# A change to a kernel

A Trainium2 kernel in raw Bass. Each change is traced through the code before it is run; then its result is given, and at the end why.

## The inputs

From the reference program:

~~~python
D_MODEL = 1024
BATCH = 1
SEQ = 256
DEPTH = 2
BLOCK = 128
EPS = 1e-6
NEG = -1e30
MLA_HEADS = 8
MLA_Q_RANK = 256
MLA_KV_RANK = 128
MLA_NOPE = 64
MLA_ROPE = 32
MLA_V = 64
MLA_WIDTH = MLA_HEADS * MLA_V
ROPE_THETA = 10000.0
SWA_HEADS = 8
SWA_KV_HEADS = 2
SWA_GROUP = SWA_HEADS // SWA_KV_HEADS
SWA_HEAD_DIM = 64
SWA_WINDOW = 128
SWA_WIDTH = SWA_HEADS * SWA_HEAD_DIM
SWA_KV_WIDTH = SWA_KV_HEADS * SWA_HEAD_DIM
DIFF_HEADS = 4
DIFF_HEAD_DIM = 64
DIFF_WIDTH = DIFF_HEADS * 2 * DIFF_HEAD_DIM
REL_BUCKETS = 32
REL_MAX_DIST = 128
REL_HEADS = SWA_HEADS + DIFF_HEADS
N_BRANCH = 3
IN_SPLITS = (MLA_Q_RANK, MLA_KV_RANK, MLA_ROPE, MLA_WIDTH,
             SWA_WIDTH, SWA_KV_WIDTH, SWA_KV_WIDTH, SWA_WIDTH,
             DIFF_WIDTH, DIFF_WIDTH, DIFF_WIDTH, DIFF_WIDTH,
             N_BRANCH * D_MODEL)
IN_COLS = sum(IN_SPLITS)
N_EVEN = (DEPTH + 1) // 2
N_ODD = DEPTH // 2
LRU_WIDTH = D_MODEL // 2
LRU_BLOCKS = 8
LRU_BLOCK = LRU_WIDTH // LRU_BLOCKS
TOP_K = 2
def setup_inputs(seed=0):
    out = dict(first_inputs(seed))
    for name, value in second_inputs(seed + 1).items():
        if name != "x":
            out[name + "_2"] = value
    return out
def setup_inputs(seed=0):
    import zlib
    import numpy as np
    out = dict(_drawn_inputs(seed))
    spreads = {}
    factors = {'g_q': 4.65,
     'sink': 8.0,
     'norm_mix_2': 2.936,
     'norm_ffn_2': 2.77,
     'norm_final_2': 8.11,
     'ev_ga_b_2': 8.0,
     'ev_gx_b_2': 8.0,
     'ev_f_b_2': 15.131,
     'od_gate_b_2': 5.156,
     'od_head_norm_2': 4.667}
    for name, (base, spread) in spreads.items():
        noise = np.random.default_rng([zlib.crc32(name.encode()), seed]).standard_normal(out[name].shape)
        drawn = base * np.exp(spread * noise) if base else spread * noise
        out[name] = __import__('jax').numpy.asarray(drawn.astype(out[name].dtype))
    for name, factor in factors.items():
        out[name] = (out[name] * factor).astype(out[name].dtype)
    return out
~~~

## The kernel

This version passes the check below. Parts that the changes do not touch are left out, as marked.

~~~python
from contextlib import ExitStack
import numpy as np
import concourse.bass as bass
from concourse import mybir
F32 = mybir.dt.float32
F32R = mybir.dt.float32r
I32 = mybir.dt.int32
U32 = mybir.dt.uint32
ALU = mybir.AluOpType
ACT = mybir.ActivationFunctionType
AX_X = mybir.AxisListType.X
P = 128
# ... lines 13 to 44 left out
    before = (j < i)
    flip = np.eye(P)[::-1]
# ... lines 47 to 53 left out
        self.known, self.counts = known, {}
    def tick(self, sem, *step, by=1):
        self.counts[sem.name] = self.counts.get(sem.name, 0) + by
        self.counts[(sem.name, *step)] = self.counts[sem.name]
        return by
    def when(self, sem, *step):
        return self.known.get((sem.name, *step), 1)
def two_blocks(nc, A, C, out, known):
    _, S, D = A["x"].shape
    L = A["w_in"].shape[0]
    KD, NT = D // P, S // P
    FF = A["ev_ffn_w1_2"].shape[2]
    NE, _, FE = A["od_exp_w1_2"].shape[1:]
    SLOT, RING = 2176, 6
    ticks = Ticks(known)
    tick, when = ticks.tick, ticks.when
# ... lines 70 to 80 left out
    def sem(name):
        return ctx.enter_context(nc.semaphore(name))
    x = sb("x", KD, S)
    h = sb("h", KD, S)
    BLK = 512
    EHALF, ERING = KD * BLK // 2, 14
    POOL = EHALF * ERING
    pool = ctx.enter_context(nc.sbuf_tensor("pool", [P, POOL], F32))[:, :]
    taken = [0]
    def place(*shape):
        n = int(np.prod(shape))
        t = pool[:, taken[0]:taken[0] + n]
        taken[0] += n
        assert taken[0] <= POOL, taken[0]
        return split(t, *shape)
    expert_ring = pool
# ... lines 97 to 99 left out
    small = sb("small", 512)
    ones_sb = sb("ones", P)
# ... lines 102 to 110 left out
    tmp = sb("tmp", 2, S, within=dense)
    dense.close()
    w_hi = [sb(f"w_hi{i}", EHALF, dt=F32R) for i in range(3)]
    w_lo = [sb(f"w_lo{i}", EHALF, dt=F32R) for i in range(3)]
# ... lines 115 to 124 left out
    before, iota = mean[256], mean[128]
    flat = place(3 * KD * S)
    gates = split(flat, 24, S)
    table_up, lines = split(flat[:, 0:12 * 384], 12, 384), flat[:, 4608:5120]
    flip, onehot_sb, window_sb = flat[:, 5120:5248], flat[0:32, 5248:5760], None
    table = place(12, 384)
# ... lines 131 to 133 left out
    cq = split(cq_flat, 3, S)
# ... lines 135 to 148 left out
    taken[0] = 0
# ... lines 150 to 157 left out
    mixed = place(8, S)
    lru_w = place(2, 4, HEAD)
# ... lines 160 to 166 stand in the diff
    gstate = place(4, S)
    chunkmask, restart = place(P), place(S)
# ... lines 169 to 174 stand in the diff
    bank = [ctx.enter_context(nc.psum_tensor(f"bank{i}", [P, 512], F32))[:, :] for i in range(8)]
    vec_at, rows = {}, []
# ... lines 177 to 182 left out
    NA = rows[-1][3]
# ... lines 184 to 188 left out
    def vec(name, i, n=1):
        a = vec_at[name] + i
        return vecs[:, a:a + n]
    cursor = [0]
    def few(n):
        cursor[0] += n
# ... lines 195 to 201 stand in the diff
    lamv, lamp, lame = split(few(4 * L), 4, L), few(2 * L), few(2 * L)
    nlam, gsub = few(L), few(L)
# ... lines 204 to 213 left out
    loaded_rows, loaded_bias, loaded_tables = sem("loaded_rows"), sem("loaded_bias"), sem("loaded_tables")
# ... lines 215 to 217 left out
    lines_out, table_in = sem("lines_out"), sem("table_in")
    slot_loaded = [sem(f"slot_loaded{i}") for i in range(RING)]
    consts_set, rows_ready = sem("consts_set"), sem("rows_ready")
    psum_ready = sem("psum_ready")
    act_step, dve_step = sem("act_step"), sem("dve_step")
# ... lines 223 to 228 stand in the diff
    scored, exp_ready, prob_ready = sem("scored"), sem("exp_ready"), sem("prob_ready")
# ... lines 230 to 242 left out
    stream = []
    where = {}
    loaded_at = []
    def item(key, src, shape=None, copies=None):
        n = len(stream)
        where[key] = n
        shape = shape or tuple(src.shape[1:])
        assert int(np.prod(shape)) <= SLOT
        at = (n % RING) * SLOT
        tile = split(ring[:, at:at + int(np.prod(shape))], *shape)
        copies = copies(tile) if copies else [(tile, src)]
        stream.append((tile, copies))
        loaded_at.append((loaded_at[n - RING] if n >= RING else 0) + 16 * len(copies))
# ... lines 256 to 264 stand in the diff
                 ("vc1", 3488, 3744), ("zc", 3744, 4000), ("zc1", 4000, 4256)]
        for key, a, b in edges:
            if key == "qb":
                for i in range(2):
                    src = cols("w_in", l, a, b)
# ... lines 270 to 279 left out
            if key == "za1":
# ... lines 281 to 285 left out
                item(("ukv", l), None, (2, 512), lambda tile: [
# ... lines 287 to 292 stand in the diff
                item(("wo" + b, l, i), cols(name, l, 512 * i, 512 * i + 512))
        for i in range(4):
            item(("out", l, i), cols("w_out", l, 256 * i, 256 * i + 256))
    for key, a, b in (("xr", 0, 256), ("xr1", 256, 512), ("yr", 512, 768), ("yr1", 768, 1024), ("qf", 1024, 1280),
                      ("qf1", 1280, 1536), ("kf", 1536, 1792), ("kf1", 1792, 2048), ("vf", 2048, 2304),
                      ("vf1", 2304, 2568)):
        item((key,), cols("ev_w_in_2", 0, a, b))
    for i in range(4):
        item(("evout", i), cols("ev_w_out_2", 0, 256 * i, 256 * i + 256))
    for i in range(FF // 256):
# ... lines 303 to 311 stand in the diff
    item(("router",), cols("od_router_2", 0, 0, NE))
    written, freed_at = {}, {}
    def wrote(*key):
        tick(psum_ready, *key)
        return 1
    def psum(eng, *key):
        eng.wait_ge(psum_ready, when(psum_ready, *key))
        return bank[known.get(("bank", *key), 0)]
    def units(l):
        return [("a", l, i, True) for i in range(8)] + [("b", l, i, True) for i in range(8)] + \
               [("c", l, i, i % 2 == 1) for i in range(8)]
# ... lines 323 to 338 left out
            halves += [(2, blk - 1, 0), (2, blk - 1, 1)]
# ... lines 340 to 345 stand in the diff
            if q == nth[3, n, 1] + 2:
# ... lines 347 to 356 left out
    scratch = nc.dram_tensor("scratch", (12, 512), F32, kind="Internal").ap()
    block = ctx.enter_context(nc.Block())
    @block.tensor
    def _(pe):
# ... lines 361 to 363 left out
        def claim(group, key, freed_by, *step):
            n = order[group][turn[group] % 4]
            turn[group] += 1
            if n in busy:
                pe.wait_ge(busy[n][0], busy[n][1])
            busy[n] = (freed_by, when(freed_by, *step))
            ticks.counts[("bank", *key)] = n
            return bank[n]
        def take(*key):
            n = where[key]
# ... lines 374 to 383 stand in the diff
        def mean_square(key, n, scale, tile=sq, first=0):
            b = claim("gemm", ("ms", *key), rstd_ready, *key)
            for k in range(n):
# ... lines 387 to 396 stand in the diff
                for k in range(K):
                    m = nc.tensor.matmul(b[:, t * width:(t + 1) * width], src[:, k, t * P:t * P + P],
                                         slot[:, k, a:a + width], start=(k == 0), stop=(k == K - 1))
            m.then_inc(psum_ready, wrote(*key))
# ... lines 401 to 414 left out
        nc.tensor.matmul(b[0:12, :], rel_bias_sb, onehot_sb, start=True, stop=True)\
            .then_inc(psum_ready, wrote("lines"))
        pe.wait_ge(consts_set, when(consts_set, "ones"))
        pe.wait_ge(const_ready, when(const_ready, "lamp"))
# ... lines 419 to 430 stand in the diff
            if br == "a":
                pe.wait_ge(rope_ready, when(rope_ready, "k", l))
                pe.wait_ge(rope_ready, when(rope_ready, "q", l, i // 4))
                pe.wait_ge(proj_ready, when(proj_ready, "kn", l, i // 2))
# ... lines 435 to 469 left out
        def values(u):
# ... lines 471 to 488 left out
            m.then_inc(psum_ready, wrote("o", br, l, i))
        def run_units(us, between):
            for n, u in enumerate(us):
                scores(u)
# ... lines 493 to 520 stand in the diff
            chunk(("kr", l), "gemm", proj_ready, ("kr", l), KD, lambda k: w[:, k, P:2 * P], lambda k: h[:, k])
# ... lines 522 to 570 left out
            def gate_share(n):
                if n % 2 == 0:
                    slot[0] = take("gcols", l, n // 2)
                chunk(("gcols", l, n), "gemm", tanh_ready, ("gcols", l, n), KD,
# ... lines 575 to 582 stand in the diff
                nc.tensor.matmul(b[:, 0:S], mean[128], subsq[:, i], start=True, stop=True)\
                    .then_inc(psum_ready, wrote("ms", "sub", l, i))
# ... lines 585 to 598 left out
            for i in range(4):
                w = take("out", l, i)
# ... lines 601 to 618 stand in the diff
                release(name + "1" * j)
        pe.wait_ge(loaded_block2, when(loaded_block2, "all"))
# ... lines 621 to 633 left out
        for i in range(4):
# ... lines 635 to 641 stand in the diff
# ... lines 642 to 644 left out
        def down(w, hd, j, last=False):
# ... lines 646 to 652 left out
        def up(i):
            w1, w3 = take("f1", i), take("f3", i)
            for j in range(2):
# ... lines 656 to 661 stand in the diff
            release("f1", i)
            release("f3", i)
        up(0)
        for i in range(NF):
# ... lines 666 to 668 left out
            for j in range(2):
                pe.wait_ge(hidden_ready, when(hidden_ready, "ffn", i, j))
                m = down(w, hidden[:, (2 * i + j) % 4], j, last=(i == NF - 1 and j == 1))
            m.then_inc(psum_ready, wrote("down", i))
# ... lines 673 to 696 stand in the diff
            for t in range(NT):
                m = nc.tensor.transpose(b[:, P * t:P * t + P], kstate[:, hd, P * t:P * t + P], ident)
            m.then_inc(psum_ready, wrote("kst", hd))
            pe.wait_ge(gla_act, when(gla_act, "kst", hd))
            o2 = [claim("attn", ("go", hd, e), gla_act, "o", hd, e) for e in range(2)]
            for t in range(NT):
                tok = slice(P * t, P * t + P)
# ... lines 704 to 709 stand in the diff
                                     gscore[:, t], start=True, stop=False, skip_group_check=True)
                for q in range(2):
# ... lines 712 to 720 left out
                    if n < CHUNKS - 1:
                        r = slice(64 * q, 64 * q + 64)
                        b = claim("gemm", ("gst", hd, n), gstate_ready, hd, n)
                        nc.tensor.matmul(b[:, 0:S], kstate_t[r, hd, t], gv[r, t, S * hd:S * hd + S],
                                         start=True, stop=True).then_inc(psum_ready, wrote("gst", hd, n))
# ... lines 726 to 728 left out
        for i in range(4):
# ... lines 730 to 740 stand in the diff
        release("router")
        for name, src, ready in (("h", h, None), ("x", x, None)):
# ... lines 743 to 783 left out
        m.then_inc(item_products, tick(item_products, by=max(span(item_products), 1)))
# ... lines 785 to 852 left out
    def _(act):
        def fetch(s, dst, src, **how):
            act.dma_start(dst, src, **how).then_inc(s, tick(s, by=16))
        for dst, ap, n, end in rows:
# ... lines 857 to 870 left out
        for dst, name in ((rot, "rot"), (cos, "cos"), (sin, "sin")):
            fetch(loaded_tables, dst, C[name])
        ticks.counts[("loaded_tables", "all")] = ticks.counts["loaded_tables"]
# ... lines 874 to 883 stand in the diff
        act.wait_ge(loaded_tables, when(loaded_tables, "all"))
        def squares(key, n, src, ready):
            for k in range(n):
                act.wait_ge(*ready(k))
                nc.scalar.activation(sq[:, k], src[:, k], ACT.Square).then_inc(sq_ready, tick(sq_ready, *key, k))
# ... lines 889 to 892 left out
        def copy_out(key, dst, n=S):
            b = psum(act, *key)
            nc.scalar.activation(dst, b[0:dst.shape[0], 0:n], ACT.Copy).then_inc(proj_ready, tick(proj_ready, *key))
        def half_tanh(key, dst):
            b = psum(act, *key)
            nc.scalar.activation(dst, b[:, 0:S], ACT.Tanh, scale=0.5).then_inc(tanh_ready, tick(tanh_ready, *key))
# ... lines 899 to 926 left out
        def run_units(us, between):
            for n, u in enumerate(us):
                exps(u)
                between(n)
# ... lines 931 to 940 stand in the diff
# ... lines 941 to 965 left out
            for j in range(2):
                b = psum(act, "vc", l, j)
                nc.scalar.activation(vc[:, :, 256 * j:256 * j + 256], b.rearrange("p (t n) -> p t n", t=NT), ACT.Copy)\
# ... lines 969 to 975 stand in the diff
                b = psum(act, "out", l, c)
# ... lines 977 to 993 left out
        for name, dst in (("yr", yr), ("qf", qf), ("kf", kf)):
# ... lines 995 to 1031 left out
        act.wait_ge(psum_ready, when(psum_ready, "ms", "mix", 1))
# ... lines 1033 to 1035 left out
        ticks.counts[("loaded_gla", "all")] = ticks.counts["loaded_gla"]
# ... lines 1037 to 1049 stand in the diff
                .then_inc(gla_act, tick(gla_act, "glog", c))
# ... lines 1051 to 1054 left out
        for hd in range(4):
# ... lines 1056 to 1060 left out
            for n in range(CHUNKS):
# ... lines 1062 to 1071 stand in the diff
                    .then_inc(sq_ready, tick(sq_ready, "gla", hd, e))
                nc.scalar.activation(go[:, 2 * hd + e], b[:, 0:S], ACT.Copy).then_inc(gla_act, tick(gla_act, "o", hd, e))
# ... lines 1074 to 1080 left out
        for name, dst in (("h", h_tok), ("x", acc)):
# ... lines 1082 to 1095 left out
        m.then_inc(item_scalar, tick(item_scalar, by=max(span(item_scalar), 1)))
# ... lines 1097 to 1099 left out
        def copy_results(sem, wait, *step):
# ... lines 1101 to 1103 left out
            m.then_inc(sem, tick(sem, *step))
        with act.Fori(0, count) as i:
            for q, (w, blk, half) in enumerate(halves):
# ... lines 1107 to 1113 stand in the diff
                for step, n in after(q):
# ... lines 1115 to 1140 left out
    def _(dve):
        V = nc.vector
        def link(m):
            m.then_inc(dve_step, tick(dve_step))
            dve.wait_ge(dve_step, ticks.counts["dve_step"])
# ... lines 1146 to 1151 left out
        for t in range(NT):
            for g in range(2):
                b = psum(dve, "xT", t, g)
                V.tensor_copy(x[:, 4 * g:4 * g + 4, P * t:P * t + P], b.rearrange("p (c n) -> p c n", n=P))\
# ... lines 1156 to 1161 stand in the diff
            .then_inc(const_ready, tick(const_ready, "lines"))
        for l in range(L):
            for j in range(2):
# ... lines 1165 to 1183 stand in the diff
            V.reciprocal(rstd[:, slot], rstd[:, slot])\
# ... lines 1185 to 1187 left out
        def gate(name, dst, *key):
            dve.wait_ge(tanh_ready, when(tanh_ready, name, *key))
            V.scalar_tensor_tensor(dst, dst, 1.0, bank_of(name, *key)[:, 0:S], ALU.add, ALU.mult)\
                .then_inc(z_ready, tick(z_ready, name, *key))
# ... lines 1192 to 1232 left out
        def output(u):
# ... lines 1234 to 1240 left out
                m = V.tensor_copy(mixed[r, 4 + c], b[r, 0:S])
# ... lines 1242 to 1257 stand in the diff
            r = inverse_root("pre", l)
# ... lines 1259 to 1283 left out
            for c in range(4):
# ... lines 1285 to 1291 stand in the diff
                link(V.scalar_tensor_tensor(o["c"][:, c], o["c"][:, c], gsub[:, l:l + 1], r, ALU.mult, ALU.mult))
                V.scalar_tensor_tensor(o["c"][:, c], o["c"][:, c], 0.5, z["c"][:, c], ALU.mult, ALU.mult)\
                    .then_inc(o_ready, tick(o_ready, "c", l, c))
            for n, br in enumerate("abc"):
                for c in range(KD):
                    b = psum(dve, "wo" + br, l, c)
                    dst = h[:, c] if br == "a" else tmp[:, c % 2]
# ... lines 1299 to 1312 left out
        def normed(key, weights):
            r = inverse_root(*key)
            for k in range(KD):
                V.scalar_tensor_tensor(h[:, k], x[:, k], weights(k), r, ALU.mult, ALU.mult)\
                    .then_inc(h_ready, tick(h_ready, *key, k))
# ... lines 1318 to 1393 left out
        for n in range(2 * NF):
# ... lines 1395 to 1398 left out
            V.tensor_tensor(hidden[:, n % 4], silu[:, n % 4], bank_of("up", i, j)[:, S:2 * S], ALU.mult)\
                .then_inc(hidden_ready, tick(hidden_ready, "ffn", i, j))
        def add_sums(name, *key):
            dve.wait_ge(psum_ready, when(psum_ready, *key))
            for c in range(KD):
                V.tensor_tensor(x[:, c], bank[4 + c // 2][:, S * (c % 2):S * (c % 2) + S], x[:, c], ALU.add)\
# ... lines 1405 to 1412 stand in the diff
        V.tensor_scalar(kintra, kintra, 1.0, None, ALU.add).then_inc(gla_dve, tick(gla_dve, "one"))
# ... lines 1414 to 1417 left out
        for hd in range(4):
# ... lines 1419 to 1421 left out
        for hd in range(4):
# ... lines 1423 to 1427 left out
        for hd in range(4):
            for n in range(CHUNKS):
                if n % 2 == 0:
# ... lines 1431 to 1436 stand in the diff
                if n == 0:
                    m = V.tensor_copy(gstate[:, hd], b[:, 0:S])
                else:
                    dve.wait_ge(gstate_ready, when(gstate_ready, hd, n - 1))
# ... lines 1441 to 1446 stand in the diff
                c = 2 * hd + e
# ... lines 1448 to 1518 left out
        m.then_inc(item_vector, tick(item_vector, by=max(span(item_vector), 1)))
# ... lines 1520 to 1525 left out
            V.tensor_tensor(a, bank[(2, 3, 6, 7)[r]], a, ALU.add).then_inc(sem, tick(sem, "add", r))
# ... lines 1527 to 1533 stand in the diff
# ... lines 1534 to 1572 left out
# ... lines 1573 to 1595 stand in the diff
# ... lines 1596 to 1621 left out
def kernel(**inputs):
# ... lines 1623 to 1627 left out
    for _ in range(3):
        nc = bacc.Bacc("TRN2", target_bir_lowering=False, num_devices=1)
        A = {n: nc.dram_tensor(f"in_{n}", a.shape, mybir.dt.from_np(a.dtype), kind="ExternalInput").ap()
# ... lines 1631 to 1637 left out
~~~

## The check

Each version is built for the chip and then run in the instruction-level simulator with its race detector on. The run must end, and the outputs must be finite and agree with the reference within bounds. A version can fail by a data race, a semaphore race, a deadlock, NaN or inf, wrong values, a read of memory that it has not written, or a refusal by the build. The simulator fills memory that was never written with NaN and refuses most reads of bytes that still belong to an earlier tile.

## Change 1, to the kernel above

~~~diff
--- before.py
+++ after.py
@@ -160,7 +160,6 @@
     taken[0] = 0
     gq, gk, glog = place(4, S), place(4, S), place(4, S)
     gv = place(NT, 1024)
-    gz, go = place(8, S), place(8, S)
     qdec, kintra, kstate = place(4, S), place(4, S), place(4, S)
     kstate_t = place(4, NT, P)
     gscore = place(2, P)
@@ -169,6 +168,11 @@
     w2lr = place(512)
     lr = place(S)
     decay = place(4, 4)
+    ERING_FIRST = 8
+    assert taken[0] <= (ERING_FIRST - 2) * EHALF
+    taken[0] = (ERING_FIRST - 2) * EHALF
+    gz, go = place(8, S), place(8, S)
+    assert taken[0] <= ERING_FIRST * EHALF
     taken[0] = 0
     hidden = place(4, S)
     silu = place(4, S)
@@ -195,7 +199,7 @@
         assert cursor[0] <= 512
         return small[:, cursor[0] - n:cursor[0]]
     c_act, c_t = few(8), few(8)
-    mod, gain, gpost = few(24), few(8), few(8)
+    modsum, mod, gain, gpost = few(24), few(24), few(8), few(8)
     sink = few(L * 8)
     rel_bias_sb = few(12)[0:32, :]
     iota8 = few(8)
@@ -223,6 +227,7 @@
     x_ready, h_ready, sq_ready, rstd_ready = sem("x_ready"), sem("h_ready"), sem("sq_ready"), sem("rstd_ready")
     lame_ready, root_ready = sem("lame_ready"), sem("root_ready")
     vecs_ready, mod_ready, const_ready = sem("vecs_ready"), sem("mod_ready"), sem("const_ready")
+    ada_ready, modsum_ready, table_ready = sem("ada_ready"), sem("modsum_ready"), sem("table_ready")
     proj_ready = sem("proj_ready")
     tanh_ready = sem("tanh_ready")
     z_ready, cn_ready, rope_ready = sem("z_ready"), sem("cn_ready"), sem("rope_ready")
@@ -256,9 +261,12 @@
     def cols(name, l, a, b, k=None):
         w = A[name][l]
         return w.rearrange("(k p) n -> p k n", p=P)[:, :, a:b]
+    ADA_ORDER, ADA_VECTOR = (0, 4, 1, 5, 2, 3), 4
     for l in range(L):
-        for i in range(12):
-            item(("ada", l, i), cols("w_ada", l, 256 * i, 256 * i + 256))
+        if l == 0:
+            for i in ADA_ORDER:
+                for j in (2 * i, 2 * i + 1):
+                    item(("ada", l, j), cols("w_ada", l, 256 * j, 256 * j + 256))
         edges = [("cq", 0, 256), ("ckv", 256, 416), ("za", 416, 672), ("za1", 672, 928), ("qb", 928, 1440),
                  ("kvb", 1440, 1696), ("zb", 1696, 1952), ("zb1", 1952, 2208), ("qc", 2208, 2464),
                  ("qc1", 2464, 2720), ("kc", 2720, 2976), ("kc1", 2976, 3232), ("vc", 3232, 3488),
@@ -287,6 +295,9 @@
                     (tile[:, j].rearrange("p (h d) -> p h d", h=8), ukv[:, :, HEAD * j:HEAD * j + HEAD])
                     for j in range(2)])
         for i in range(12):
+            if i % 2 == 0 and l + 1 < L:
+                for j in (i, i + 1):
+                    item(("ada", l + 1, j), cols("w_ada", l + 1, 256 * j, 256 * j + 256))
             item(("gcols", l, i), cols("w_in", l, 4256 + 256 * i, 4512 + 256 * i))
         for b, name in (("a", "w_o_mla"), ("b", "w_o_swa"), ("c", "w_o_diff")):
             for i in range(2):
@@ -303,9 +314,9 @@
         item(("f1", i), cols("ev_ffn_w1_2", 0, 256 * i, 256 * i + 256))
         item(("f3", i), cols("ev_ffn_w3_2", 0, 256 * i, 256 * i + 256))
         item(("f2", i), A["ev_ffn_w2_2"][0][256 * i:256 * i + 256].rearrange("(k p) n -> p k n", p=P))
-    for key, a, b in (("gq", 0, 256), ("gq1", 256, 512), ("gk", 512, 768), ("gk1", 768, 1024), ("gv", 1024, 1280),
+    for key, a, b in (("gq", 0, 256), ("gq1", 256, 512), ("gk", 512, 768), ("gk1", 768, 1024), ("lr", 3072, 3088), ("gv", 1024, 1280),
                       ("gv1", 1280, 1536), ("gv2", 1536, 1792), ("gv3", 1792, 2048), ("gg", 2048, 2304),
-                      ("gg1", 2304, 2560), ("gg2", 2560, 2816), ("gg3", 2816, 3088)):
+                      ("gg1", 2304, 2560), ("gg2", 2560, 2816), ("gg3", 2816, 3072)):
         item((key,), cols("od_w_in_2", 0, a, b))
     for i in range(4):
         item(("odout", i), cols("od_w_out_2", 0, 256 * i, 256 * i + 256))
@@ -340,6 +351,9 @@
     NH = len(halves)
     assert NH % 3 == 0 and NH % ERING == 0
     nth = {hf: q for q, hf in enumerate(halves)}
+    def ring_slot(q):
+        n = (q + ERING_FIRST) % ERING
+        return expert_ring[:, EHALF * n:EHALF * n + EHALF]
     def after(q):
         steps = []
         for n in range(NBLK):
@@ -374,10 +388,12 @@
             pe.wait_ge(slot_loaded[n % RING], loaded_at[n])
             return stream[n][0]
         def release(*key):
-            freed_at[where[key]] = ticks.counts["psum_ready"]
-        def chunk(key, group, freed_by, step, K, left, right, cols=S, rows=P, base=0):
+            freed_at[where[key]] = (psum_ready, ticks.counts["psum_ready"])
+        def chunk(key, group, freed_by, step, K, left, right, cols=S, rows=P, base=0, fresh=None):
             b = claim(group, key, freed_by, *step)
             for k in range(K):
+                if fresh:
+                    pe.wait_ge(h_ready, when(h_ready, *fresh, k))
                 m = nc.tensor.matmul(b[base:base + rows, 0:cols], left(k), right(k), start=(k == 0), stop=(k == K - 1))
             m.then_inc(psum_ready, wrote(*key))
             return b
@@ -387,10 +403,10 @@
                 pe.wait_ge(sq_ready, when(sq_ready, *key, k))
                 m = nc.tensor.matmul(b[:, 0:S], mean[scale], tile[:, first + k], start=(k == 0), stop=(k == n - 1))
             m.then_inc(psum_ready, wrote("ms", *key))
-        def project(slot, key, n, freed_by, src=h, K=KD, first=0):
+        def project(slot, key, n, freed_by, src=h, K=KD, first=0, fresh=None):
             for m in range(n):
                 chunk((*key, first + m), "gemm", freed_by, (*key, first + m), K,
-                      lambda k: slot[:, k, P * m:P * m + P], lambda k: src[:, k])
+                      lambda k: slot[:, k, P * m:P * m + P], lambda k: src[:, k], fresh=fresh if m == 0 else None)
         def project_tokens(slot, key, width, freed_by, src=h, K=KD, a=0):
             b = claim("gemm", key, freed_by, *key)
             for t in range(NT):
@@ -419,12 +435,6 @@
         b = claim("gemm", ("lams",), lame_ready, "lame")
         nc.tensor.matmul(b[:, 0:2 * L], ones_sb[0:HEAD, 0:P], lamp[0:HEAD, :], start=True, stop=True)\
             .then_inc(psum_ready, wrote("lams"))
-        pe.wait_ge(table_in, when(table_in, "all"))
-        pe.wait_ge(loaded_tables, when(loaded_tables, "all"))
-        for i in range(12):
-            b = claim("gemm", ("table", i), const_ready, "table", i)
-            nc.tensor.matmul(b[:, 0:384], flip, table_up[:, i], start=True, stop=True)\
-                .then_inc(psum_ready, wrote("table", i))
         def scores(u):
             br, l, i, _ = u
             b = claim("attn", ("s", br, l, i), *((exp_ready, "exp", br, l, i) if br == "a" else (scored, br, l, i)))
@@ -493,28 +503,44 @@
                 between(n)
                 if n > 0 and us[n - 1][3]:
                     turn_probs(us[n - 1])
-                    if n > 1:
-                        pass
                     values(us[n - 1])
             turn_probs(us[-1])
             values(us[-1])
         pe.wait_ge(vecs_ready, when(vecs_ready, "c_act"))
+        def modulation(l, i):
+            b = claim("gemm", ("mod", l, i), modsum_ready, l, i)
+            pe.wait_ge(ada_ready, when(ada_ready, l, i))
+            for a in range(2):
+                for j in range(2):
+                    m = nc.tensor.matmul(b[:, 2 * a + j:2 * a + j + 1], tmp[:, a, P * j:P * j + P], ones_sb[:, 0:1],
+                                         start=True, stop=True)
+            m.then_inc(psum_ready, wrote("mod", l, i))
         for l in range(L):
-            b = claim("gemm", ("mod", l), mod_ready, "mod", l)
-            for i in range(12):
-                w = take("ada", l, i)
-                for j in range(2):
-                    for k in range(KD):
-                        m = nc.tensor.matmul(b[:, 2 * i + j:2 * i + j + 1], w[:, k, P * j:P * j + P],
-                                             c_act[:, k:k + 1], start=(k == 0), stop=(k == KD - 1))
-                m.then_inc(psum_ready, wrote("mod", l, i))
-                release("ada", l, i)
-            ticks.counts[("psum_ready", "mod", l)] = ticks.counts["psum_ready"]
+            if l == 0:
+                for i in ADA_ORDER:
+                    if i < ADA_VECTOR:
+                        modulation(l, i)
+                    else:
+                        b = claim("gemm", ("mod", l, i), modsum_ready, l, i)
+                        for a in range(2):
+                            w = take("ada", l, 2 * i + a)
+                            for j in range(2):
+                                for k in range(KD):
+                                    m = nc.tensor.matmul(b[:, 2 * a + j:2 * a + j + 1], w[:, k, P * j:P * j + P],
+                                                         c_act[:, k:k + 1], start=(k == 0), stop=(k == KD - 1))
+                        m.then_inc(psum_ready, wrote("mod", l, i))
+                        for a in range(2):
+                            release("ada", l, 2 * i + a)
             mean_square(("pre", l), KD, 1024)
-            for k in range(KD):
-                pe.wait_ge(h_ready, when(h_ready, "pre", l, k))
+            if l == 0:
+                pe.wait_ge(table_in, when(table_in, "all"))
+                pe.wait_ge(loaded_tables, when(loaded_tables, "all"))
+                for i in range(12):
+                    b = claim("gemm", ("table", i), table_ready, "table", i)
+                    nc.tensor.matmul(b[:, 0:384], flip, table_up[:, i], start=True, stop=True)\
+                        .then_inc(psum_ready, wrote("table", i))
             w = take("cq", l)
-            project(w, ("cq", l), 2, proj_ready)
+            project(w, ("cq", l), 2, proj_ready, fresh=("pre", l))
             release("cq", l)
             w = take("ckv", l)
             project(w, ("ckv", l), 1, proj_ready)
@@ -575,8 +601,12 @@
                       lambda k: slot[0][:, k, P * (n % 2):P * (n % 2) + P], lambda k: h[:, k])
                 if n % 2:
                     release("gcols", l, n // 2)
+                if n % 4 == 1 and n > 4 and l + 1 < L:
+                    modulation(l + 1, n // 4 - 1)
             slot = [None]
             run_units(units(l), gate_share)
+            if l + 1 < L:
+                modulation(l + 1, 5)
             for i in range(4):
                 b = claim("gemm", ("ms", "sub", l, i), rstd_ready, "sub", l, i)
                 pe.wait_ge(sq_ready, when(sq_ready, "sub", l, i, 0))
@@ -601,18 +631,15 @@
                 project(w, ("out", l), 2, yo_ready, first=2 * i)
                 release("out", l, i)
             mean_square(("post", l), KD, 1024)
-        def normed(key):
-            mean_square(key, KD, 1024)
-            for k in range(KD):
-                pe.wait_ge(h_ready, when(h_ready, *key, k))
-        normed(("mix", 0))
+        mean_square(("mix", 0), KD, 1024)
         for name in ("xr", "yr", "qf", "kf", "vf"):
             for j in range(2):
                 w = take(name + "1" * j)
                 if name == "vf":
                     project_tokens(w, ("vf", j), 256, proj_ready)
                 else:
-                    project(w, (name,), 2, proj_ready, first=2 * j)
+                    project(w, (name,), 2, proj_ready, first=2 * j,
+                            fresh=("mix", 0) if (name, j) == ("xr", 0) else None)
                 if name == "vf" and j == 1:
                     chunk(("flog",), "gemm", clog_ready, ("flog",), KD, lambda k: w[:, k, 256:264],
                           lambda k: h[:, k], rows=8)
@@ -635,7 +662,7 @@
             w = take("evout", i)
             project(w, ("evout",), 2, x_ready, first=2 * i, src=mixed)
             release("evout", i)
-        normed(("ffn", 0))
+        mean_square(("ffn", 0), KD, 1024)
         def clear_sums():
             for n in range(4):
                 if 4 + n in busy:
@@ -656,6 +683,8 @@
                 b = claim("gemm", ("up", i, j), hidden_ready, "ffn", i, j)
                 for a, w in enumerate((w1, w3)):
                     for k in range(KD):
+                        if i == j == a == 0:
+                            pe.wait_ge(h_ready, when(h_ready, "ffn", 0, k))
                         m = nc.tensor.matmul(b[:, S * a:S * a + S], w[:, k, P * j:P * j + P], h[:, k],
                                              start=(k == 0), stop=(k == KD - 1))
                 m.then_inc(psum_ready, wrote("up", i, j))
@@ -673,24 +702,34 @@
             release("f2", i)
         for n in range(4):
             busy[4 + n] = (x_ready, when(x_ready, "ffn", 2 * n + 1))
-        normed(("mix", 1))
-        for name, n in (("gq", 2), ("gk", 2), ("gv", 4), ("gg", 4)):
-            for j in range(n):
-                key = name + ["", "1", "2", "3"][j]
-                w = take(key)
-                if name == "gv":
-                    project_tokens(w, ("gv", j), 256, proj_ready)
-                else:
-                    project(w, (name,), 2, z_ready if name == "gg" else proj_ready, first=2 * j)
-                if key == "gg3":
-                    chunk(("lr",), "gemm", proj_ready, ("lr",), KD, lambda k: w[:, k, 256:272], lambda k: h[:, k],
-                          rows=16)
-                release(key)
+        mean_square(("mix", 1), KD, 1024)
+        for name in ("gq", "gk"):
+            for j in range(2):
+                w = take(name + "1" * j)
+                project(w, (name,), 2, proj_ready, first=2 * j, fresh=("mix", 1) if (name, j) == ("gq", 0) else None)
+                release(name + "1" * j)
+        w = take("lr")
+        chunk(("lr",), "gemm", proj_ready, ("lr",), KD, lambda k: w[:, k], lambda k: h[:, k], rows=16)
+        release("lr")
+        w = take("gv")
+        project_tokens(w, ("gv", 0), 256, proj_ready)
+        release("gv")
         pe.wait_ge(proj_ready, when(proj_ready, "lr"))
         pe.wait_ge(loaded_gla, when(loaded_gla, "all"))
         for c in range(4):
             chunk(("glog", c), "gemm", gla_act, ("glog", c), 1, lambda k: w2lr[0:16, P * c:P * c + P],
                   lambda k: lr[0:16, :])
+        for j in range(1, 4):
+            w = take("gv" + str(j))
+            project_tokens(w, ("gv", j), 256, proj_ready)
+            release("gv" + str(j))
+        def output_gate(hd, e):
+            key = "gg" + ["", "1", "2", "3"][hd]
+            w = take(key)
+            chunk(("gg", 2 * hd + e), "gemm", z_ready, ("gg", 2 * hd + e), KD,
+                  lambda k: w[:, k, P * e:P * e + P], lambda k: h[:, k])
+            if e:
+                release(key)
         for hd in range(4):
             pe.wait_ge(gla_dve, when(gla_dve, "kstate", hd))
             b = claim("gemm", ("kst", hd), gla_act, "kst", hd)
@@ -704,6 +743,7 @@
                 b = claim("gemm", ("gs", hd, t), gscore_ready, hd, t)
                 nc.tensor.matmul(b[:, 0:P], kintra[:, hd, tok], qdec[:, hd, tok], start=True, stop=True)\
                     .then_inc(psum_ready, wrote("gs", hd, t))
+                output_gate(hd, t)
                 pe.wait_ge(gscore_ready, when(gscore_ready, hd, t))
                 for e in range(2):
                     nc.tensor.matmul(o2[e][:, tok], gv[:, t, S * hd + P * e:S * hd + P * e + P],
@@ -730,11 +770,13 @@
             w = take("odout", i)
             project(w, ("odout",), 2, x_ready, first=2 * i, src=go)
             release("odout", i)
-        normed(("ffn", 1))
+        mean_square(("ffn", 1), KD, 1024)
         w = take("router")
         b = claim("gemm", ("logits",), route_ready, "logits")
         for t in range(NT):
             for k in range(KD):
+                if t == 0:
+                    pe.wait_ge(h_ready, when(h_ready, "ffn", 1, k))
                 m = nc.tensor.matmul(b[:, 8 * t:8 * t + 8], h[:, k, P * t:P * t + P], w[:, k], start=(k == 0),
                                      stop=(k == KD - 1))
         m.then_inc(psum_ready, wrote("logits"))
@@ -874,10 +916,10 @@
         act.wait_ge(consts_set, when(consts_set, "eps"))
         act.wait_ge(vecs_ready, when(vecs_ready, "all"))
         nc.scalar.activation(c_t, vec("c", 0, 8), ACT.Tanh, scale=0.5).then_inc(act_step, tick(act_step, "c"))
+        act.wait_ge(const_ready, when(const_ready, "lines"))
+        act.dma_start(scratch, lines[0:12, :]).then_inc(lines_out, tick(lines_out, "all", by=16))
         b = psum(act, "lams")
         nc.scalar.activation(lame, b[:, 0:2 * L], ACT.Exp).then_inc(lame_ready, tick(lame_ready, "lame"))
-        act.wait_ge(const_ready, when(const_ready, "lines"))
-        act.dma_start(scratch, lines[0:12, :]).then_inc(lines_out, tick(lines_out, "all", by=16))
         act.wait_ge(lines_out, when(lines_out, "all"))
         shifted = bass.AP(tensor=scratch.tensor, offset=0, ap=[[1, P], [512, 12], [1, 384]])
         act.dma_start(table_up, shifted).then_inc(table_in, tick(table_in, "all", by=16))
@@ -931,10 +973,28 @@
                 if n > 0 and us[n - 1][3]:
                     turned_out(us[n - 1])
             turned_out(us[-1])
+        def modulation(l, i):
+            b = psum(act, "mod", l, i)
+            if l > 0:
+                act.wait_ge(mod_ready, when(mod_ready, "mod", l - 1))
+            nc.scalar.activation(modsum[:, 4 * i:4 * i + 4], b[:, 0:4], ACT.Copy)\
+                .then_inc(modsum_ready, tick(modsum_ready, l, i))
+        def gate_share(l, n):
+            half_tanh(("gcols", l, n), gates[:, n])
+            if n % 4 == 1 and n > 4 and l + 1 < L:
+                modulation(l + 1, n // 4 - 1)
         for l in range(L):
             squares(("pre", l), KD, x, lambda k: (x_ready, when(x_ready, "in", NT - 1, 1) if l == 0 else
                                                   when(x_ready, "l", l - 1, k)))
+            if l == 0:
+                for i in ADA_ORDER:
+                    modulation(l, i)
             root("pre", l)
+            if l == 0:
+                for i in range(12):
+                    b = psum(act, "table", i)
+                    nc.scalar.activation(table[:, i], b[:, 0:384], ACT.Copy)\
+                        .then_inc(table_ready, tick(table_ready, "table", i))
             for c, key in enumerate((("cq", l, 0), ("cq", l, 1), ("ckv", l, 0))):
                 b = psum(act, *key)
                 name = ("q", l, c) if c < 2 else ("kv", l, 0)
@@ -969,7 +1029,9 @@
                     .then_inc(proj_ready, tick(proj_ready, "vc", l, j))
             for c in range(4):
                 half_tanh(("zc", l, c), z["c"][:, c])
-            run_units(units(l), lambda n: half_tanh(("gcols", l, n), gates[:, n]))
+            run_units(units(l), lambda n: gate_share(l, n))
+            if l + 1 < L:
+                modulation(l + 1, 5)
             for c in range(4):
                 root("sub", l, c, slot=c)
             for c in range(KD):
@@ -1037,13 +1099,12 @@
         for name, dst in (("gq", gq), ("gk", gk)):
             for c in range(4):
                 copy_out((name, c), dst[:, c])
-        for j in range(4):
+        copy_out(("lr",), lr[0:16, :])
+        def values_out(j):
             b = psum(act, "gv", j)
             nc.scalar.activation(gv[:, :, 256 * j:256 * j + 256], b.rearrange("p (t n) -> p t n", t=NT), ACT.Copy)\
                 .then_inc(proj_ready, tick(proj_ready, "gv", j))
-        for c in range(KD):
-            half_tanh(("gg", c), gz[:, c])
-        copy_out(("lr",), lr[0:16, :])
+        values_out(0)
         for c in range(4):
             b = psum(act, "glog", c)
             nc.scalar.activation(glog[:, c], b[:, 0:S], ACT.Identity, bias=vec("od_gate_b_2", c))\
@@ -1062,10 +1123,14 @@
                 nc.scalar.activation(kstate[:, hd, 64 * n:64 * n + 64], glog[:, hd, 64 * n:64 * n + 64], ACT.Exp,
                                      scale=-1.0, bias=glog[:, hd, 64 * n + 63:64 * n + 64])\
                     .then_inc(gla_act, tick(gla_act, "es", hd))
+        for j in range(1, 4):
+            values_out(j)
         for hd in range(4):
             b = psum(act, "kst", hd)
             nc.scalar.activation(kstate_t[:, hd].rearrange("p a b -> p (a b)"), b[:, 0:S], ACT.Copy)\
                 .then_inc(gla_act, tick(gla_act, "kst", hd))
+            for e in range(2):
+                half_tanh(("gg", 2 * hd + e), gz[:, 2 * hd + e])
             for e in range(2):
                 b = psum(act, "go", hd, e)
                 nc.scalar.activation(sq[:, 2 * hd + e], b[:, 0:S], ACT.Square)\
@@ -1107,7 +1172,7 @@
                 act.wait_ge(expert_loaded[q % ERING], i * (16 * NH // ERING) + 16 * (q // ERING + 1))
                 act.wait_ge(item_products, at(item_products, i, "half", q - 3) if q >= 3 else
                             at(item_products, i, "half", q - 3 + NH, items=-1))
-                nc.scalar.activation(w_hi[q % 3], expert_ring[:, EHALF * (q % ERING):EHALF * (q % ERING + 1)], ACT.Copy)\
+                nc.scalar.activation(w_hi[q % 3], ring_slot(q), ACT.Copy)\
                     .then_inc(item_scalar, tick(item_scalar, "hi", q))
                 if q == 1:
                     copy_results(item_scalar, (item_products, at(item_products, i, "half", NH - 1, items=-1)), "y")
@@ -1156,6 +1221,33 @@
                     .then_inc(x_ready, tick(x_ready, "in", t, g))
         b = psum(dve, "vecs")
         V.tensor_copy(vecs[:, 0:NA + NB], b[:, 0:NA + NB]).then_inc(vecs_ready, tick(vecs_ready, "all"))
+        dve.wait_ge(act_step, when(act_step, "c"))
+        dve.wait_ge(vecs_ready, when(vecs_ready, "all"))
+        link(V.scalar_tensor_tensor(c_act, c_t, 1.0, vec("c", 0, 8), ALU.add, ALU.mult))
+        V.tensor_scalar(c_act, c_act, 0.5, None, ALU.mult).then_inc(vecs_ready, tick(vecs_ready, "c_act"))
+        def modulation(l, i, ks=range(KD)):
+            if i > 0 and 0 in ks:
+                dve.wait_ge(psum_ready, when(psum_ready, "mod", l, i - 1))
+            ws = []
+            for a in range(2):
+                n = where["ada", l, 2 * i + a]
+                dve.wait_ge(slot_loaded[n % RING], loaded_at[n])
+                ws.append(stream[n][0])
+            for k in ks:
+                for a in range(2):
+                    if k == 0:
+                        m = V.tensor_scalar(tmp[:, a], ws[a][:, k], c_act[:, k:k + 1], None, ALU.mult)
+                    else:
+                        dve.wait_ge(dve_step, when(dve_step, "ada", l, i, k - 1, a))
+                        m = V.scalar_tensor_tensor(tmp[:, a], ws[a][:, k], c_act[:, k:k + 1], tmp[:, a],
+                                                   ALU.mult, ALU.add)
+                    if k < KD - 1:
+                        m.then_inc(dve_step, tick(dve_step, "ada", l, i, k, a))
+                    else:
+                        m.then_inc(ada_ready, tick(ada_ready, l, i))
+            for a in range(2 * (KD - 1 in ks)):
+                freed_at[where["ada", l, 2 * i + a]] = (ada_ready, ticks.counts["ada_ready"])
+        modulation(0, 0)
         b = psum(dve, "lines")
         dve.wait_ge(loaded_bias, when(loaded_bias, "all"))
         V.tensor_tensor(lines[0:12, :], b[0:12, :], window_sb, ALU.add)\
@@ -1165,19 +1257,12 @@
                 V.tensor_tensor(lamp[0:HEAD, 2 * l + j:2 * l + j + 1], lamv[0:HEAD, 2 * j, l:l + 1],
                                 lamv[0:HEAD, 2 * j + 1, l:l + 1], ALU.mult)\
                     .then_inc(const_ready, tick(const_ready, "lamp"))
-        dve.wait_ge(act_step, when(act_step, "c"))
-        dve.wait_ge(vecs_ready, when(vecs_ready, "all"))
-        link(V.scalar_tensor_tensor(c_act, c_t, 1.0, vec("c", 0, 8), ALU.add, ALU.mult))
-        V.tensor_scalar(c_act, c_act, 0.5, None, ALU.mult).then_inc(vecs_ready, tick(vecs_ready, "c_act"))
         dve.wait_ge(lame_ready, when(lame_ready, "lame"))
         for l in range(L):
             link(V.tensor_tensor(nlam[:, l:l + 1], lame[:, 2 * l + 1:2 * l + 2], lame[:, 2 * l:2 * l + 1], ALU.subtract))
             V.tensor_scalar(nlam[:, l:l + 1], nlam[:, l:l + 1], -lam_init(l), None, ALU.add)
             V.tensor_scalar(gsub[:, l:l + 1], vec("g_sub", l), 1.0 - lam_init(l), None, ALU.mult)\
                 .then_inc(dve_step, tick(dve_step, "lam"))
-        for i in range(12):
-            b = psum(dve, "table", i)
-            V.tensor_copy(table[:, i], b[:, 0:384]).then_inc(const_ready, tick(const_ready, "table", i))
         dve.wait_ge(loaded_tables, when(loaded_tables, "all"))
         def inverse_root(*key, slot=0):
             dve.wait_ge(root_ready, when(root_ready, *key))
@@ -1242,16 +1327,20 @@
             else:
                 m = V.scalar_tensor_tensor(o[br][r, c], b[r, 0:S], 0.5, z[br][r, c], ALU.mult, ALU.mult)
             m.then_inc(o_ready, tick(o_ready, br, l, i))
-        def run_units(us):
+        def run_units(us, between=lambda n: None):
             for n, u in enumerate(us):
                 stats(u)
+                between(n)
                 normalise(u)
                 if n > 0 and us[n - 1][3]:
                     output(us[n - 1])
             output(us[-1])
         for l in range(L):
-            b = psum(dve, "mod", l)
-            V.tensor_tensor(mod, b[:, 0:24], vec("b_ada", 24 * l, 24), ALU.add).then_inc(mod_ready, tick(mod_ready, "mod", l))
+            if l == 0:
+                for i in range(1, ADA_VECTOR):
+                    modulation(l, i)
+            dve.wait_ge(modsum_ready, when(modsum_ready, l, ADA_ORDER[-1] if l == 0 else 5))
+            V.tensor_tensor(mod, modsum, vec("b_ada", 24 * l, 24), ALU.add).then_inc(mod_ready, tick(mod_ready, "mod", l))
             dve.wait_ge(mod_ready, when(mod_ready, "mod", l))
             V.tensor_tensor(gpost, mod[:, 16:24], vec("g_post", 8 * l, 8), ALU.mult)
             link(V.scalar_tensor_tensor(gain, mod[:, 8:16], 1.0, vec("g_pre", 8 * l, 8), ALU.add, ALU.mult))
@@ -1285,7 +1374,7 @@
                 gate("zb", z["b"][:, c], l, c)
             for c in range(4):
                 gate("zc", z["c"][:, c], l, c)
-            run_units(units(l))
+            run_units(units(l), lambda n: modulation(l + 1, n // 4, range(2 * (n % 4), 2 * (n % 4) + 2)) if l + 1 < L else None)
             for c in range(4):
                 r = inverse_root("sub", l, c, slot=c)
                 dve.wait_ge(oc_ready, when(oc_ready, "sq", l, c))
@@ -1405,8 +1494,6 @@
                     .then_inc(x_ready, tick(x_ready, name, c))
         add_sums("ffn", "down", NF - 1)
         normed(("mix", 1), lambda k: vec("norm_mix_2", 8 + k))
-        for c in range(KD):
-            gate("gg", gz[:, c], c)
         dve.wait_ge(gla_act, when(gla_act, "glog", 3))
         V.scalar_tensor_tensor(kintra, glog, -1.0, glog, ALU.mult, ALU.max).then_inc(gla_dve, tick(gla_dve, "abs"))
         dve.wait_ge(gla_act, when(gla_act, "exp"))
@@ -1431,6 +1518,8 @@
                     b = psum(dve, "gs", hd, n // 2)
                     V.tensor_tensor(gscore[:, n // 2], b[:, 0:P], chunkmask, ALU.mult)\
                         .then_inc(gscore_ready, tick(gscore_ready, hd, n // 2))
+                    if n:
+                        gate("gg", gz[:, 2 * hd], 2 * hd)
                 if n == CHUNKS - 1:
                     continue
                 b = psum(dve, "gst", hd, n)
@@ -1441,6 +1530,7 @@
                     m = V.scalar_tensor_tensor(gstate[:, hd], gstate[:, hd], decay[:, hd, n:n + 1], b[:, 0:S],
                                                ALU.mult, ALU.add)
                 m.then_inc(gstate_ready, tick(gstate_ready, hd, n))
+            gate("gg", gz[:, 2 * hd + 1], 2 * hd + 1)
             r = inverse_root("gla", hd, slot=hd)
             dve.wait_ge(gla_act, when(gla_act, "o", hd, 1))
             for e in range(2):
@@ -1527,7 +1617,7 @@
         with dve.Fori(0, count) as i:
             for q, (w, blk, half) in enumerate(halves):
                 dve.wait_ge(item_scalar, at(item_scalar, i, "hi", q))
-                V.tensor_tensor(w_lo[q % 3], expert_ring[:, EHALF * (q % ERING):EHALF * (q % ERING + 1)],
+                V.tensor_tensor(w_lo[q % 3], ring_slot(q),
                                 w_hi[q % 3].bitcast(F32), ALU.subtract).then_inc(item_vector, tick(item_vector, "lo", q))
                 for step, n in after(q):
                     if step == "add":
@@ -1573,23 +1663,30 @@
     def _(sp):
         sp.dma_start(xin, A["x"][0].rearrange("(t p) d -> p t d", p=P)).then_inc(x_in, tick(x_in, "x", by=16))
         sp.dma_start(ident, C["ident"]).then_inc(x_in, tick(x_in, "ident", by=16))
-        for n, (_, copies) in enumerate(stream):
-            if n >= RING:
-                sp.wait_ge(psum_ready, freed_at[n - RING])
-            for tile, src in copies:
-                sp.dma_start(tile, src).then_inc(slot_loaded[n % RING], 16)
-        sp.wait_ge(psum_ready, when(psum_ready, "odout", KD - 1))
         w13 = {w: A[f"od_exp_w{w}_2"].rearrange("l e (a k p) f -> (l e) a p k f", a=2, p=P) for w in (1, 3)}
         w2 = A["od_exp_w2_2"].rearrange("l e (a k p) n -> (l e) a p k n", k=2, p=P)
         def load(e, q):
             w, blk, half = halves[q]
-            dst = expert_ring[:, EHALF * (q % ERING):EHALF * (q % ERING + 1)]
+            dst = ring_slot(q)
             if w == 2:
                 src, dst = w2[e, 2 * blk + half], split(dst, 2, D)
             else:
                 src, dst = w13[w][e, half][:, :, BLK * blk:BLK * blk + BLK], split(dst, 4, BLK)
             sp.dma_start(dst, src).then_inc(expert_loaded[q % ERING], 16)
-        for q in range(ERING):
+        sp.wait_ge(loaded_rows, when(loaded_rows, "all"))
+        for n, (_, copies) in enumerate(stream):
+            if n >= RING:
+                sp.wait_ge(*freed_at[n - RING])
+            for tile, src in copies:
+                sp.dma_start(tile, src).then_inc(slot_loaded[n % RING], 16)
+            if n == where[("gv3",)]:
+                for q in range(ERING - ERING_FIRST):
+                    load(0, q)
+        sp.wait_ge(psum_ready, when(psum_ready, "ms", "gla", 3))
+        for q in range(ERING - ERING_FIRST, ERING - 2):
+            load(0, q)
+        sp.wait_ge(psum_ready, when(psum_ready, "odout", KD - 1))
+        for q in range(ERING - 2, ERING):
             load(0, q)
         sp.wait_ge(route_ready, when(route_ready, "items"))
         count = sp.value_load(item_count[0:1, 0:1].bitcast(I32), min_val=NE, max_val=MAXI)
~~~

### Trace

1. Hunks in order.
 - Pool: `gz, go` move to offset `(ERING_FIRST - 2) * EHALF`.
 - `small`: `modsum` takes 24 more columns. New semaphores are `ada_ready`, `modsum_ready` and `table_ready`.
 - Stream: ada items are reordered for l=0 and interleaved with gcols for l=1. `lr` becomes its own item.
 - `ring_slot(q)` offsets the expert ring by 8. `freed_at` now holds (semaphore, count).
 - PE: `fresh` waits, table matmuls moved, `modulation` through `tmp`, and `output_gate` inside the GLA loop.
 - ACT: scratch DMA moved up; `modulation` copies into `modsum`; table copies; `values_out`; gz tanh per head.
 - DVE: `c_act` computed earlier; `modulation` multiplies weights by `c_act` into `tmp`; table copies gone; gz gates moved.
 - SP: waits `loaded_rows`, then preloads experts in three parts.

2. Pool space. EHALF = 8*512/2 = 2048 columns. The GLA buffers total gq, gk, glog 3072; gv 2048 (5120); qdec, kintra, kstate 3072 (8192); kstate_t 1024 (9216); gscore 256 (9472); gstate 1024 (10496); chunkmask and restart 384 (10880); w2lr 512, lr 256, decay 16 (11664). The bound is 6*2048 = 12288. gz and go then run from 12288 to 16384 = 8*2048. Both assertions hold.

3. Do the expert preloads land on live bytes? q=0..5 go to slots 8..13, from column 16384 up. They are issued after the `gv3` item, which waits for the item six earlier, `gk`, to be freed. That needs the `mix 1` norm, past block 1 and the dense FFN. q=6..11 go to slots 0..5 after `ms gla 3`, whose inputs are the squares of the last head's output, behind that head's matmuls. q=12,13 go to slots 6,7 (gz, go) after `odout` KD-1. Both expert readers use `ring_slot(q)`, and `expert_loaded[q % ERING]` keeps its counts. These bytes are free in time.

4. Layer 0 ada ring. Stream indices 0,1 = ada 0,1; 2,3 = ada 8,9; 4,5 = ada 2,3; 6,7 = ada 10,11; 8,9 = ada 4,5; 10,11 = ada 6,7. Index 6 waits for index 0, freed by `ada_ready` after DVE `modulation(0, 0)`. Index 8 waits for PE's release after `wrote("mod", l, 4)`. Index 10 waits for DVE `modulation(0, 1)`. PE order 0,4,1,5,2,3 matches, so no cycle appears here.

5. Layer 1 interleaving as a possible deadlock. Four items come per four units: ada, ada, gcols, gcols. DVE spends n=0..3 on i=0 with k pairs 0-1 through 6-7. At n=4, i=1 waits for `psum "mod", 1, 0`, which PE issues at n=5 after `scores(5)` and `gate_share(5)`. gcols 2 sits at relative position 6 and needs position 0 freed, which DVE did at n=3. `turn_probs(3)` comes earlier in PE order, and DVE has done `normalise(3)` by then. For the last trip, n=20 waits for `mod 1,4`, issued at n=21. The final i=5 is issued after the loop, when DVE ended it at n=23. The bodies of `scores` and `stats` are partly left out, but the printed lines form no cycle.

6. `modsum` and mod waits. ACT writes `modsum` for l=1 only after `mod_ready "mod" 0`. DVE reads after `modsum_ready` of i=3 for l=0, the last in `ADA_ORDER`, or of i=5 for l=1. ACT writes in that order, so every column is set.

7. `tmp` reuse. A new i writes `tmp` at k=0 only after `psum "mod", l, i - 1`, PE's last read. For layer 1 i=0 PE's earlier read, mod 0,3, is covered by the `modsum_ready` wait. The later `tmp[:, c % 2]` in the wo loop follows `psum(dve, "wo"...)`, which PE issues after `modulation(l + 1, 5)`. Within a modulation, k>0 waits `dve_step "ada" ... k - 1, a` before rereading `tmp`.

8. `c_act`: who writes it before its new reader? The printed DVE order is:
 `link(V.scalar_tensor_tensor(c_act, c_t, 1.0, ...))`
 `V.tensor_scalar(c_act, c_act, 0.5, None, ALU.mult).then_inc(vecs_ready, tick(vecs_ready, "c_act"))`
 then `modulation(0, 0)`. In its first trip i=0, so the `psum_ready` wait is skipped. The only waits are `slot_loaded[0]` and `slot_loaded[1]`. Then k=0, a=0 runs `V.tensor_scalar(tmp[:, a], ws[a][:, k], c_act[:, k:k + 1], ...)`. The link covers only the first of the two writes.

9. Is that order given elsewhere? `slot_loaded` is raised by SP's weight DMAs, behind `x_in` loads and `loaded_rows`; none waits on `vecs_ready "c_act"`. PE does wait for it before its own reads, but DVE does not. The weights may arrive long before or after, yet nothing makes them follow the c_act write. The Trainium skill's VectorE page says the drain between Vector operations does not make a same-engine read-after-write safe, and names exactly a per-partition scalar operand read stale when no semaphore stands between. The same page's held rule would make an instruction wait for earlier ones, but it needs differing start quadrants. All these SBUF operands span the 128 partitions from partition 0, so it does not close the pair. The kernel itself waits on such pairs: `link(...)` on the line above, `dve.wait_ge(mod_ready, ...)` after writing `mod`, and `gstate_ready` before rereading `gstate`.

10. Extent. k=0, a=0 is exposed directly, and a=1 has only one unsynchronised neighbour between. From k=1 the `dve_step` wait on a later instruction stands after the c_act write. In the old code DVE never read `c_act` after the scale; only PE did, behind its `vecs_ready "c_act"` wait. So the unordered read is new and is on every schedule.

11. Table moved to ACT. The visible text has no DVE wait on `table_ready`. PE's gemm claims for later banks wait on it, since 12 tables rotate over four banks and the cq, ckv and following claims inherit `table_ready` waits. Later PSUM results then carry the order to DVE.

12. Scratch DMA moved before `lams`. `lines` depends on DVE after `modulation(0, 0)`; that needs c_t, vecs and streamed weights, none of which needs `lame`. PE's `lams` needs lamp, which DVE writes after lines. No cycle.

13. GLA gates. `output_gate(hd, t)` claims a gemm bank freed by `z_ready`. DVE gates 2hd after the second gscore and 2hd+1 after the state loop. PE claims four banks in rotation; ACT's tanh for the head follows its `kst` copy, whose transposes PE issued earlier. The remaining middle lines are not printed, and nothing visible locks.

14. Weighing: the pools, rings and semaphore counts close. The first fault met is DVE reading `c_act` as a scalar operand in `modulation(0, 0)` with no wait after its own write. It occurs at start-up, before any other doubtful place. The forecast is that the race detector will report unordered accesses to `c_act`.

Verdict before the run: it fails with a data race (chance of passing: 14 in 100).

### Result

The version failed with a data race.

~~~text
RaceCondition: Single-core race (core 0)
READ(small) without proper synchronization with prior op WRITE(small) which is DVE instruction #12, but this READ is only synchronized with DVE instructions through #11.
Prior Instruction I-6758 : DVE TensorScalarPtr wait:S[dve_step]>=1 out=[dt.float32@small_set:[[512, 128], [1, 8]]] in=[dt.float32@small_set:[[512, 128], [1, 8]], 0.5] op0=AluOpType.mult reverse0=False op1=AluOpType.bypass reverse1=False apply_transpose=False is_tensor_scalar_addr=False is_scalar_tensor_tensor=False is_tensor_tensor_scan=False negate_second_output=False  update:S[vecs_ready]++1
Current Instruction I-6761 : DVE TensorScalarPtr wait:S[slot_loaded1]>=16 out=[dt.float32@tmp_set:[[512, 128], [1, 256]]] in=[dt.float32@ring_set:[[13056, 128], [1, 256]], dt.float32@small_set:[[512, 128], [1, 1]]] op0=AluOpType.mult reverse0=False op1=AluOpType.bypass reverse1=False apply_transpose=False is_tensor_scalar_addr=False is_scalar_tensor_tensor=False is_tensor_tensor_scan=False negate_second_output=False  update:S[dve_step]++1
~~~

## Trying a fix

Steps 8 to 10 found this fault. The WRITE(small), DVE #12 and I-6758, is the 0.5 scale of `c_act`, raising `vecs_ready`; I-6761, waiting only for `slot_loaded1`, reads its [1, 1] scalar in `modulation(0, 0)`, synchronised through #11, the linked write. The repair can supply a DVE wait for `"c_act"`.

~~~diff
--- before.py
+++ after.py
@@ -1248,4 +1248,5 @@
             for a in range(2 * (KD - 1 in ks)):
                 freed_at[where["ada", l, 2 * i + a]] = (ada_ready, ticks.counts["ada_ready"])
+        dve.wait_ge(vecs_ready, when(vecs_ready, "c_act"))
         modulation(0, 0)
         b = psum(dve, "lines")
~~~

The wait counts the completion of the scale itself, so every later DVE read of `c_act`, in both layers, follows it. The increment comes from an instruction already issued by DVE, so the wait cannot form a cycle, and no count or space changes. The risk lies in faults hidden behind this early stop: uses of `tmp` before the layer 1 modulation, the `table` reader and the moved `gz` gates rest partly on left-out lines. Passing is more likely than not. Chance of passing: 71 in 100.

The patched version passed the check.

The run confirms that one DVE wait closes the reported pair and that no second fault shows; the patched version was not run on a chip. The message prints only the `slot_loaded1` wait on I-6761, but the code makes DVE wait for `slot_loaded[0]` before it as well; neither wait follows the scale of `c_act`. The patch cures the fault: the wait orders exactly the write that the first product needs, and no part of the change is given up. It also covers the later `modulation` calls, which run after it in DVE order. The forecast's doubts about `tmp`, `table` and `gz` rested partly on left-out lines.

## Why change 1 failed

The deciding rule is that program order on VectorE does not make a read-after-write safe; the reader has to wait for the completion of the last write, or for something that is ordered after that completion, or an explicit drain has to stand between. The message applies it, and the Trainium skill's VectorE page states its first part, that a same-engine read-after-write is not safe by itself. In the kernel before the change, the printed reader after the scaling was PE, behind `pe.wait_ge(vecs_ready, when(vecs_ready, "c_act"))`.

A chip can be harmed: that page reports a scalar operand read stale between consecutive Vector operations. Here an unscaled `c_act` column could enter the first product, unless the weights arrive late (not run).

The trace in hindsight. The trace's forecast was right. Steps 8 and 9 decided it, and both hold.

Steps 5 and 13 rested partly on left-out bodies of `scores`, `stats` and the GLA loop, and step 11 on the left-out `order` table. The patched version keeps those lines, so the pool overlay, weight ring, `tmp` reuse and moved gates, examined in steps 2 to 7 and 11 to 13, pass in the simulator. That settles nothing about the chip. The trace named no second fault, and the run showed none.

To carry over. When a computation moves onto the engine that produces its operand, check that the new reader waits for the last write of that operand, directly or through an event that is ordered after it. On VectorE, a wait for data that can arrive before that write is complete, or a wait covering only the write before it, does not do.
